# A change to a kernel

A Trainium2 kernel in Tile. Each change is traced through the code before it is run; then its result is given, and at the end why.

## The inputs

From the reference program:

~~~python
D_MODEL = 1024
BATCH = 1
SEQ = 256
DEPTH = 2
HEAD_DIM = 64
D_MIX = D_MODEL
D_FF = 2752
EPS = 1e-6
NEG_INF = -1e30
BLOCK = 128
CONV_CH = D_MODEL // 2
CONV_WIDTH = 31
SWA_Q_HEADS = (D_MIX - CONV_CH) // HEAD_DIM
SWA_KV_HEADS = 2
SWA_GROUP = SWA_Q_HEADS // SWA_KV_HEADS
SWA_WINDOW = 128
EVEN_IN = 2 * CONV_CH + (SWA_Q_HEADS + 2 * SWA_KV_HEADS) * HEAD_DIM
DIL_HEADS = 8
DIL_PAIRS = ((128, 1), (512, 4), (2048, 16))
POOL_CH = D_MIX - DIL_HEADS * HEAD_DIM
POOL_SIZES = (2, 4, 8, 16)
POOL_GROUP = POOL_CH // len(POOL_SIZES)
ODD_IN = 3 * DIL_HEADS * HEAD_DIM + POOL_CH
N_EVEN = (DEPTH + 1) // 2
N_ODD = DEPTH // 2
CTX_LEN = 256
GRID_W = 64
ROPE_THETA = 10000.0
NEG_INF_2 = -1e30
NA_HEADS = 8
NA_WIN_H = 8
NA_WIN_W = 16
DIFF_HEADS = 4
DIFF_QK_DIM = 64
DIFF_V_DIM = 128
DENSE_BLOCK = 128
SWA_Q_HEADS_2 = 16
SWA_KV_HEADS_2 = 4
SWA_BLOCK = 128
PEER_HEADS = 8
PEER_NKEYS = 128
PEER_EXPERTS = PEER_NKEYS * PEER_NKEYS
PEER_QDIM = 256
PEER_TOPK = 16
def setup_inputs(seed=0):
    out = dict(first_inputs(seed))
    for name, value in second_inputs(seed + 1).items():
        if name != "x":
            out[name + "_2"] = value
    return out
def setup_inputs(seed=0):
    import zlib
    import numpy as np
    out = dict(_drawn_inputs(seed))
    spreads = {}
    factors = {'ev_conv_b': 2.997,
     'ev_ln_b': 5.692,
     'ev_q_norm_g': 7.985,
     'ev_k_norm_g': 8.0,
     'ev_sinks': 8.0,
     'od_q_norm_g': 8.0,
     'od_k_norm_g': 8.0,
     'b_mod_2': 3.36,
     'norm1_g_2': 7.694,
     'norm2_g_2': 5.63,
     'na_rpb_2': 8.0,
     'diff_lambda_2': 6.382,
     'diff_subln_g_2': 7.201,
     'swa_sink_2': 8.0}
    for name, (base, spread) in spreads.items():
        noise = np.random.default_rng([zlib.crc32(name.encode()), seed]).standard_normal(out[name].shape)
        drawn = base * np.exp(spread * noise) if base else spread * noise
        out[name] = __import__('jax').numpy.asarray(drawn.astype(out[name].dtype))
    for name, factor in factors.items():
        out[name] = (out[name] * factor).astype(out[name].dtype)
    return out
~~~

## The kernel

This version passes the check below. Parts that the changes do not touch are left out, as marked.

~~~python
import numpy as np
import concourse.bass as bass
import concourse.tile as tile
from concourse import mybir
F = mybir.dt.float32
R = mybir.dt.float32r
I32 = mybir.dt.int32
U32 = mybir.dt.uint32
AF = mybir.ActivationFunctionType
OP = mybir.AluOpType
AX = mybir.AxisListType
PSUM = bass.MemoryType.PSUM
D, S, P, KD = 1024, 256, 128, 8
FF = 2752
FT = (FF + P - 1) // P
EPS = 1e-6
NEG = -1e30
BIG = 3e38
LAM0 = 0.8 - 0.6
NE = 16384
RING0, RING1 = 32, 64
BG = 1000000
ROWS = 2
def _pm(v):
    v = np.asarray(v)
    return np.moveaxis(v.reshape(-1, P), -1, 0)
def _mt(w):
    k, n = w.shape
    return w.reshape(k // P, P, n // P, P).transpose(1, 2, 0, 3).reshape(P, -1)
def _rt(w):
    k, n = w.shape
    return w.reshape(k // P, P, n).transpose(1, 0, 2).reshape(P, -1)
def _pair_cols(w, nh):
    k = w.shape[0]
    return w.reshape(k, 2, nh // 2, 64).transpose(0, 2, 1, 3).reshape(k, nh * 64)
def _gqa_cols(w):
    k = w.shape[0]
    return w.reshape(k, 2, 2, 4, 64).transpose(0, 1, 3, 2, 4).reshape(k, 1024)
VEC = {}
def _vecs(i):
    cols, at = [], 0
    def put(name, a):
        nonlocal at
        a = np.ascontiguousarray(a).reshape(P, -1)
        VEC[name] = (at, a.shape[1])
        at += a.shape[1]
        cols.append(a)
    put("norm_g", _pm(i["norm_g"]))
    put("norm1", _pm(i["norm1_g_2"]))
# ... lines 50 to 62 left out
CON = {}
def _consts():
    cols, at = [], 0
    def put(name, a):
        nonlocal at
        a = np.asarray(a, np.float32).reshape(P, -1)
        CON[name] = (at, a.shape[1])
        at += a.shape[1]
        cols.append(a)
    p = np.arange(P)
    put("ident", np.eye(P))
# ... lines 74 to 92 left out
    put("iota16", np.tile(np.arange(16), (P, 1)))
    put("iota", np.tile(p, (P, 1)))
    return np.concatenate(cols, axis=1)
MSK = ("ev", "odm", "odc", "win")
def _masks():
    d = np.arange(S)[:, None] - np.arange(S)[None, :]
    ev = np.where((d >= 0) & (d < 128), 0.0, NEG)
    c = (((d >= 0) & (d <= 128)) * 1.0 + ((d >= 0) & (d % 4 == 0)) + ((d >= 0) & (d % 16 == 0)))
    odm = np.where(c > 0, 0.0, NEG)
    win = np.where(np.abs(d) <= 128, 0.0, NEG)
    m = np.stack([ev, odm, c, win])
    m = m.reshape(4, 2, P, S).transpose(2, 0, 1, 3).reshape(P, -1)
    cnt = np.stack([1.0 / np.minimum(np.arange(1, S + 1), w) for w in (2, 4, 8, 16)])
    cnt = np.broadcast_to(cnt.reshape(1, -1), (P, 4 * S))
    return np.concatenate([m, cnt], axis=1).astype(np.float32)
def _na_bias(rpb):
    t = np.arange(S)
    r, c = t // 64, t % 64
    cs = np.clip(c - 8, 0, 48)
    dr = r[None, :] - r[:, None] + 7
    dc = c[None, :] - c[:, None] + 15
    ok = (c[None, :] >= cs[:, None]) & (c[None, :] < cs[:, None] + 16)
    b = np.where(ok[None], rpb[:, dr, np.clip(dc, 0, 30)], np.float32(NEG)).astype(rpb.dtype)
    return b.reshape(8, 2, P, S).transpose(2, 0, 1, 3).reshape(P, -1)
def prep(i):
# ... lines 118 to 141 left out
    a["plw"] = i["od_pool_w"][0].transpose(1, 0, 2).reshape(P, -1)
    w = i["w_in_even_2"][0]
    a["e2w"] = np.concatenate([_mt(w[:, :1024]), _rt(w[:, 1024:1536]), _mt(w[:, 1536:2560]), _rt(w[:, 2560:])], axis=1)
    a["e2o"] = _mt(i["w_out_even_2"][0])
    w = i["w_in_odd_2"][0]
    a["o2w"] = np.concatenate([_mt(_gqa_cols(w[:, :1024])), _mt(w[:, 1024:1280]), _rt(w[:, 1280:])], axis=1)
    a["o2o"] = _mt(_gqa_cols(i["w_out_odd_2"][0].T).T)
    a["wmod"] = i["w_mod_2"].reshape(2 * D, 6 * D)
    a["wq"] = np.concatenate([_mt(x) for x in i["peer_wq_2"]])
    k = i["peer_keys_2"]
    a["keys"] = k.reshape(2, 16, P, P).transpose(0, 3, 1, 2).reshape(2 * P, -1)
    a["pu"] = i["peer_u_2"][0]
    a["ut"] = i["peer_u_2"].reshape(2, P, P, KD, P).transpose(0, 4, 2, 3, 1).reshape(2 * P, -1)
    a["pv"] = i["peer_v_2"].reshape(2 * NE, D)
    return {n: np.ascontiguousarray(x) for n, x in a.items()}
class Chain:
    def __init__(self, name, ppool, ps, dma):
        self.name, self.ppool, self.ps, self.dma = name, ppool, ps, dma
        self.cls = {}
    def use(self, pool, **bufs):
        for c, n in bufs.items():
            self.cls[c.strip("_")] = (pool, n)
        return self
class Kern:
    def __init__(self, tc, ap, out, dbg=None):
        self.tc, self.nc, self.ap, self.out, self.dbg = tc, tc.nc, ap, out, dbg or {}
        self.n = 0
    def nm(self, s):
        self.n += 1
        return f"{s}{self.n}"
    def tap(self, name, ap):
        if name in self.dbg:
            self.nc.sync.dma_start(self.dbg[name], ap)
    def const(self, shape, dt=F, name=None):
        return self.cpool.tile(shape, dt, name=name or self.nm("c"))
    def t(self, ch, cls, shape, dt=F):
        n = int(np.prod(shape[1:]))
        lim = {"8": 2048, "4": 1024, "2": 512, "1": 256, "u": 288, "s": 16, "r": 1024, "k": 1024, "x": 1024, "g": 128, "H": 1024, "L": 1024, "a": 256}[cls]
        assert n <= lim, (cls, shape)
        pool, bufs = ch.cls[cls]
        tl = pool.tile([P, lim], dt, name=self.nm(ch.name + cls), tag=ch.name + cls, bufs=bufs)
        v = tl[:, :n]
        if len(shape) == 3:
            v = v.rearrange("p (a b) -> p a b", a=shape[1])
        elif len(shape) == 4:
            v = v.rearrange("p (a b c) -> p a b c", a=shape[1], b=shape[2])
        return v
    def t8(self, ch, dt=F):
        if "8" in ch.cls:
            v = self.t(ch, "8", [P, KD, S], dt)
            return [v[:, k, :] for k in range(KD)]
        v = [self.t(ch, "4", [P, 4, S], dt) for _ in range(2)]
        return [v[k // 4][:, k % 4, :] for k in range(KD)]
    def p(self, ch, n=512):
        tl = ch.ppool.tile([P, 512], F, name=self.nm(ch.name + "p"), tag=ch.name + "p", bufs=ch.ps)
        return tl[:, :n]
    def vec(self, name, i=0, n=1):
        at, _ = VEC[name]
        return self.vt[:, at + i:at + i + n]
    def con(self, name):
        at, n = CON[name]
        return self.ct[:, at:at + n]
    def wt(self, ch, src, rows=P):
        nc = self.nc
        n = src.shape[-1]
        raw = self.t(ch, "r", [P, 1024])
        L = self.t(ch, "L", [P, 1024], R)
        H = self.t(ch, "H", [P, 1024], R)
        f = raw[:rows, :n]
        ch.dma.dma_start(f, src)
        nc.scalar.copy(H[:rows, :n], f)
        nc.vector.tensor_tensor(out=L[:rows, :n], in0=f, in1=H[:rows, :n].bitcast(F), op=OP.subtract)
        return H, L
    def mm3(self, out, w, x, first=True, last=True, skip=False):
        (wh, wl), (xh, xl) = w, x
        mm = self.nc.tensor.matmul
        mm(out, wh, xh, start=first, stop=False, skip_group_check=skip)
        mm(out, wh, xl, start=False, stop=False, skip_group_check=skip)
        mm(out, wl, xh, start=False, stop=last, skip_group_check=skip)
    def split(self, src, H, L, eng=None):
        self.nc.scalar.copy(H, src)
        self.nc.vector.tensor_tensor(out=L, in0=src, in1=H.bitcast(F), op=OP.subtract)
    def mtiles(self, ch, w, ms, x, evac, col0=0, kd=KD):
        xH, xL = x
        ms = list(ms)
        for i in range(0, len(ms), 2):
            grp = ms[i:i + 2]
            ps = self.p(ch)
            for j, m in enumerate(grp):
                c = col0 + m * kd * P
                H, L = self.wt(ch, w[:, c:c + kd * P])
                o = ps[:, j * S:(j + 1) * S]
                for k in range(kd):
                    sl = slice(k * P, (k + 1) * P)
                    self.mm3(o, (H[:, sl], L[:, sl]), (xH[k], xL[k]), k == 0, k == kd - 1)
            for j, m in enumerate(grp):
                evac(m, ps[:, j * S:(j + 1) * S])
    def rtiles(self, ch, w, col0, n, x, evac):
        xH, xL = x
        per = 1024 // n
        pss = [self.p(ch) for _ in range(2)]
        for i in range(KD // per):
            c = col0 + i * 1024
            H, L = self.wt(ch, w[:, c:c + 1024])
            for tt in range(2):
                ts = slice(tt * P, (tt + 1) * P)
                for j in range(per):
                    k = i * per + j
                    sl = slice(j * n, (j + 1) * n)
                    o = pss[tt][:, :n]
                    mm = self.nc.tensor.matmul
                    mm(o, xH[k][:, ts], H[:, sl], start=k == 0, stop=False)
                    mm(o, xL[k][:, ts], H[:, sl], start=False, stop=False)
                    mm(o, xH[k][:, ts], L[:, sl], start=False, stop=k == KD - 1)
        for tt in range(2):
            evac(tt, pss[tt][:, :n])
    def rstd(self, ch, ps, scale):
        nc = self.nc
        n = ps.shape[-1]
        v, r, q = (self.t(ch, "1", [P, n]) for _ in range(3))
        nc.scalar.activation(r, ps, AF.Abs_reciprocal_sqrt, bias=self.eps, scale=scale)
        nc.scalar.activation(v, ps, AF.Identity, bias=self.eps, scale=scale)
        nc.scalar.activation(q, r, AF.Square)
        nc.vector.scalar_tensor_tensor(out=v, in0=v, scalar=-0.5, in1=q, op0=OP.mult, op1=OP.mult)
        nc.vector.scalar_tensor_tensor(out=r, in0=v, scalar=1.5, in1=r, op0=OP.add, op1=OP.mult)
        return r
    def sumsq(self, ch, srcs, w):
        ps = self.p(ch, S)
        for i, s in enumerate(srcs):
            q = self.t(ch, "1", [P, S])
            self.nc.scalar.activation(q, s, AF.Square)
            self.nc.tensor.matmul(ps, w, q, start=i == 0, stop=i == len(srcs) - 1)
        return ps
    def norm(self, ch, x, a, sh=None, keep=False):
        nc = self.nc
        r = self.rstd(ch, self.sumsq(ch, [x[:, k, :] for k in range(KD)], self.con("ones")), 1.0 / D)
        H, L = self.t8(ch, R), self.t8(ch, R)
        h = self.t8(ch) if keep else None
        for k in range(KD):
            t = h[k] if keep else self.t(ch, "1", [P, S])
            nc.vector.scalar_tensor_tensor(out=t, in0=x[:, k, :], scalar=a[:, k:k + 1], in1=r, op0=OP.mult, op1=OP.mult)
            if sh is not None:
                nc.scalar.activation(t, t, AF.Identity, bias=sh[:, k:k + 1])
            self.split(t, H[k], L[k])
        return (H, L, h) if keep else (H, L)
    def axpy(self, x, ps, s):
        self.nc.vector.scalar_tensor_tensor(out=x, in0=ps, scalar=s, in1=x, op0=OP.mult, op1=OP.add)
    def ffn(self, ch, x, fi, a):
# ... lines 290 to 294 left out
        def down(m, rows, gH, gL):
            H, L = self.wt(ch, dn[fi * FF + m * P:fi * FF + m * P + rows, :], rows)
            for j in range(KD):
                o = acc[j // 2][:, (j % 2) * S:(j % 2 + 1) * S]
                sl = slice(j * P, (j + 1) * P)
                self.mm3(o, (H[:rows, sl], L[:rows, sl]), (gH[:rows], gL[:rows]),
                         m == 0 and j % 2 == 0, m == FT - 1 and j % 2 == 1, skip=True)
        for m in range(FT):
            rows = min(P, FF - m * P)
            ps = self.p(ch)
            for g in range(2):
                c = m * 2 * KD * P + g * KD * rows
                H, L = self.wt(ch, gu[fi * P:(fi + 1) * P, c:c + KD * rows])
# ... lines 308 to 321 left out
        for j in range(KD):
            self.axpy(x[:, j, :], acc[j // 2][:, (j % 2) * S:(j % 2 + 1) * S], 0.5)
    def probs(self, ch, q, segs, sink=None, mult=None, causal=False, norm=True):
        nc = self.nc
        ns = len(segs)
        cls = "2" if ns == 1 else "4"
        Pt = self.t(ch, cls, [P, 2, ns * S])
        nm = self.t(ch, "s", [P, 2])
        l = self.t(ch, "s", [P, 4])
        for qt in range(2):
            n = P if causal and qt == 0 else S
            ps = self.p(ch)
            for i, (k, m) in enumerate(segs):
                nc.tensor.matmul(ps[:, i * S:i * S + n], q[:, qt * P:(qt + 1) * P], k[:, :n], start=True, stop=True)
            init = sink if sink is not None else BIG
            b = nm[:, qt:qt + 1]
            sm = {}
            for i, (k, m) in enumerate(segs):
                o = ps[:, i * S:i * S + n]
                if m is None:
                    assert sink is None or i
                    if init is BIG:
                        nc.vector.tensor_reduce(out=b, in_=o, axis=AX.X, op=OP.max, negate=True)
                    else:
                        z = self.t(ch, "s", [P, 1])
                        nc.vector.tensor_reduce(out=z, in_=o, axis=AX.X, op=OP.max, negate=True)
                        nc.vector.tensor_tensor(out=b, in0=z, in1=init, op=OP.min)
                else:
                    sm[i] = self.t(ch, "1", [P, n])
                    nc.vector.tensor_tensor_reduce(out=sm[i], in0=o, in1=m[:, qt, :n], scale=-1.0, scalar=init,
                                                   op0=OP.add, op1=OP.min, accum_out=b)
                init = b
            for i, (k, m) in enumerate(segs):
                o = Pt[:, qt, i * S:i * S + n]
                src, sc = (sm[i], -1.0) if i in sm else (ps[:, i * S:i * S + n], 1.0)
                acc = l[:, 2 * i + qt:2 * i + qt + 1]
                if mult is None:
                    nc.scalar.activation(o, src, AF.Exp, bias=b, scale=sc, accum_out=acc)
                else:
                    nc.scalar.activation(o, src, AF.Exp, bias=b, scale=sc)
                    nc.vector.scalar_tensor_tensor(out=o, in0=o, scalar=1.0, in1=mult[:, qt, :n], op0=OP.mult,
                                                   op1=OP.mult, accum_out=acc)
        lt = l[:, 0:2]
        if ns == 2:
            nc.vector.tensor_tensor(out=lt, in0=lt, in1=l[:, 2:4], op=OP.add)
        if sink is not None:
            e = self.t(ch, "s", [P, 2])
            for qt in range(2):
                nc.scalar.activation(e[:, qt:qt + 1], sink, AF.Exp, bias=nm[:, qt:qt + 1], scale=-1.0)
            nc.vector.tensor_tensor(out=lt, in0=lt, in1=e, op=OP.add)
        r = self.t(ch, "s", [P, 2])
        nc.vector.reciprocal(r, lt)
        if not norm:
            return Pt, r
        for qt in range(2):
            n = P if causal and qt == 0 else ns * S
            nc.vector.tensor_scalar(Pt[:, qt, :n], Pt[:, qt, :n], r[:, qt:qt + 1], None, op0=OP.mult)
        return Pt
    def transP(self, ch, Pt, ns, causal=False):
        nc = self.nc
        out = []
        for i in range(ns):
            ps = self.p(ch)
            sb = self.t(ch, "2", [P, 2, S])
            for st in range(2):
                for qt in range(2):
                    if causal and st == 1 and qt == 0:
                        continue
                    c = i * S + st * P
                    nc.tensor.transpose(ps[:, st * S + qt * P:st * S + (qt + 1) * P], Pt[:, qt, c:c + P], self.con("ident"))
            if causal:
                nc.scalar.copy(sb[:, 0, :], ps[:, :S])
                nc.scalar.copy(sb[:, 1, P:], ps[:, S + P:])
            else:
                nc.scalar.copy(sb.rearrange("p a b -> p (a b)"), ps)
            for st in range(2):
                out.append((sb[:, st, :], 1 if causal and st == 1 else 0))
        return out
    def pv(self, out, pT, vs):
        n = len(pT)
        for i, ((pt, q0), v) in enumerate(zip(pT, vs)):
            self.nc.tensor.matmul(out[:, q0 * P:], v, pt[:, q0 * P:], start=i == 0, stop=i == n - 1)
    def heads(self, ch, specs, oH, oL, tile0):
        for j, pair in enumerate(specs):
            po = self.p(ch, S)
            for s, sp in enumerate(pair):
                Pt = self.probs(ch, sp["q"], sp["segs"], sp.get("sink"), sp.get("mult"), sp.get("causal", False))
                pT = self.transP(ch, Pt, len(sp["segs"]), sp.get("causal", False))
                self.pv(po[s * 64:(s + 1) * 64, :], pT, sp["vs"])
            self.split(po, oH[tile0 + j], oL[tile0 + j])
    def headnorm(self, ch, ps, g, scale=None):
        nc = self.nc
        r = self.rstd(ch, self.sumsq(ch, [ps], self.con("blk")), 1.0 / 64)
        return r
    def bcast_mask(self, ch, i, cls="2"):
        m = self.t(ch, cls, [P, 2, S])
        self.nc.sync.dma_start(m, self.ap["msk"][:, i * 512:(i + 1) * 512].rearrange("p (a b) -> p a b", a=2))
        return m
    def even1(self, ch, x, a):
        nc = self.nc
        W = self.ap["evw"]
        h = self.norm(ch, x, a)
        val, u = {}, {}
        def ev_val(m, ps):
            val[m] = self.t(ch, "1", [P, S])
            nc.scalar.copy(val[m], ps)
        def ev_gate(m, ps):
            g = self.t(ch, "1", [P, S])
            nc.scalar.activation(g, ps, AF.Sigmoid)
            u[m - 4] = self.t(ch, "u", [P, 30 + S])
            nc.gpsimd.memset(u[m - 4][:, :30], 0.0)
            nc.vector.tensor_tensor(out=u[m - 4][:, 30:], in0=val[m - 4], in1=g, op=OP.mult)
        self.mtiles(ch, W, range(0, 4), h, ev_val)
        self.mtiles(ch, W, range(4, 8), h, ev_gate)
        q, kk = {}, {}
        def hn(dst, key, g):
            def f(m, ps):
                r = self.headnorm(ch, ps, g)
                dst[m] = self.t(ch, "1", [P, S])
                nc.vector.scalar_tensor_tensor(out=dst[m], in0=ps, scalar=g, in1=r, op0=OP.mult, op1=OP.mult)
            return f
        gq = self.t(ch, "s", [P, 1])
        nc.vector.tensor_scalar(gq, self.vec("ev_q_norm_g"), 0.125, None, op0=OP.mult)
        self.mtiles(ch, W, [12], h, hn(kk, 0, self.vec("ev_k_norm_g")))
        self.mtiles(ch, W, range(8, 12), h, hn(q, 0, gq))
        v = self.t(ch, "1", [P, 2, P])
        self.rtiles(ch, W, 13 * 1024, P, h, lambda tt, ps: nc.scalar.copy(v[:, tt, :], ps))
        cv = []
        for c in range(4):
            o = self.t(ch, "1", [P, S])
            eng = nc.vector
            w = self.vec("conv_w", c * 31, 31)
            eng.tensor_scalar(o, u[c][:, 0:S], w[:, 0:1], self.vec("conv_b", c), op0=OP.mult, op1=OP.add)
            for j in range(1, 31):
                eng.scalar_tensor_tensor(out=o, in0=u[c][:, j:j + S], scalar=w[:, j:j + 1], in1=o, op0=OP.mult, op1=OP.add)
            cv.append(o)
        oH, oL = self.t8(ch, R), self.t8(ch, R)
        mask = self.bcast_mask(ch, 0)
        specs = []
        for j in range(4):
            pair = []
            for s in range(2):
                hh = j + 4 * s
                b = slice(s * 64, (s + 1) * 64)
                pair.append(dict(q=q[8 + j][b], segs=[(kk[12][b], mask)], vs=[v[:, t, s * 64:(s + 1) * 64] for t in range(2)],
                                 sink=self.nsink[:, hh:hh + 1], causal=True))
            specs.append(pair)
        self.heads(ch, specs, oH, oL, 4)
        ps = self.p(ch, S)
        for c in range(4):
            nc.tensor.matmul(ps, self.con("ones"), cv[c], start=c == 0, stop=c == 3)
        mu = self.t(ch, "1", [P, S])
        nc.scalar.activation(mu, ps, AF.Copy, scale=1.0 / 512)
# ... lines 475 to 477 left out
        for c in range(4):
            nc.vector.tensor_tensor(out=cv[c], in0=cv[c], in1=r, op=OP.mult)
            nc.scalar.activation(cv[c], cv[c], AF.Silu, bias=self.vec("ln_b", c), scale=self.vec("ln_g", c))
            self.split(cv[c], oH[c], oL[c])
        self.mtiles(ch, self.ap["evo"], range(8), (oH, oL), lambda m, ps: self.axpy(x[:, m, :], ps, 1.0))
    def odd1(self, ch, x, a):
        nc = self.nc
        W = self.ap["odw"]
        h = self.norm(ch, x, a)
        q, kk, u = {}, {}, {}
        def hn(dst, g):
            def f(m, ps):
                r = self.headnorm(ch, ps, g)
                dst[m] = self.t(ch, "1", [P, S])
                nc.vector.scalar_tensor_tensor(out=dst[m], in0=ps, scalar=g, in1=r, op0=OP.mult, op1=OP.mult)
            return f
# ... lines 494 to 497 left out
        v = self.t(ch, "4", [P, 2, 512])
        self.rtiles(ch, W, 8192, 512, h, lambda tt, ps: nc.scalar.copy(v[:, tt, :], ps))
        def ev_u(m, ps):
            u[m] = self.t(ch, "1", [P, S])
            nc.scalar.copy(u[m], ps)
        self.mtiles(ch, W, range(4), h, ev_u, col0=12288)
        oH, oL = self.t8(ch, R), self.t8(ch, R)
        mask, mult = self.bcast_mask(ch, 1), self.bcast_mask(ch, 2)
        cnt = self.t(ch, "4", [P, 4, S])
        nc.sync.dma_start(cnt, self.ap["msk"][:, 2048:3072].rearrange("p (a b) -> p a b", a=4))
        specs = []
        for j in range(4):
            pair = []
            for s in range(2):
                b = slice(s * 64, (s + 1) * 64)
                hh = 2 * j + s
                pair.append(dict(q=q[j][b], segs=[(kk[4 + j][b], mask)], mult=mult, causal=True,
                                 vs=[v[:, t, hh * 64:(hh + 1) * 64] for t in range(2)]))
            specs.append(pair)
        self.heads(ch, specs, oH, oL, 0)
        plw = self.wt(ch, self.ap["plw"])
        for g in range(4):
# ... lines 520 to 536 left out
            nc.vector.tensor_scalar(t, ps, self.vec("pool_scale", g), None, op0=OP.mult)
            self.split(t, oH[4 + g], oL[4 + g])
        self.mtiles(ch, self.ap["odo"], range(8), (oH, oL), lambda m, ps: self.axpy(x[:, m, :], ps, 1.0))
    def modsetup(self):
        self.sc = self.const([P, KD, 2])
        self.nc.scalar.activation(self.sc.rearrange("p a b -> p (a b)"), self.vec("c", 0, 16), AF.Silu)
        self.mod = [(self.const([P, 2, 6, KD]), self.const([P, 2, 2, KD])) for _ in range(2)]
    def modulation(self, ch, l):
        nc = self.nc
        mod, ga = self.mod[l]
        for r in range(3):
            ps = self.p(ch)
            for k in range(KD):
                for h in range(2):
# ... lines 551 to 553 left out
                    for j in range(2):
                        q = (2 * h + j) * 32
                        nc.tensor.matmul(ps[q:q + 2, :], self.sc[:, k, :], raw[:, j * 512:(j + 1) * 512], start=k == 0,
                                         stop=k == KD - 1, skip_group_check=True)
            sb = self.t(ch, "2", [P, 512])
            nc.gpsimd.memset(sb, 0.0)
            for j in range(4):
                nc.scalar.copy(sb[32 * j:32 * j + 2, :], ps[32 * j:32 * j + 2, :])
            pt = self.p(ch)
            for i in range(4):
                nc.tensor.transpose(pt[:, i * P:(i + 1) * P], sb[:, i * P:(i + 1) * P], self.con("ident"))
            for t in range(2):
                m = slice(r * 16, (r + 1) * 16)
                nc.vector.tensor_tensor(out=mod[:, t].rearrange("p a b -> p (a b)")[:, m].rearrange("p (j i) -> p j i", j=4),
                                        in0=pt.rearrange("p (i j q) -> p q j i", i=4, j=4)[:, t],
                                        in1=self.vec("b_mod", l * 48 + r * 16, 16).rearrange("p (j i) -> p j i", j=4), op=OP.add)
        for t in range(2):
            for i, (nm, c) in enumerate((("norm1", 1), ("norm2", 4))):
                nc.vector.scalar_tensor_tensor(out=ga[:, t, i], in0=mod[:, t, c], scalar=1.0,
                                               in1=self.vec(nm, l * KD, KD), op0=OP.add, op1=OP.mult)
    def rope(self, ch, ps, cos, sin):
        nc = self.nc
        t0 = self.t(ch, "1", [P, S])
        nc.scalar.copy(t0, ps)
        p2 = self.p(ch, S)
        nc.tensor.matmul(p2, self.con("perm"), t0, start=True, stop=True)
        b = self.t(ch, "1", [P, S])
        nc.vector.tensor_tensor(out=b, in0=p2, in1=self.con(sin), op=OP.mult)
        nc.vector.tensor_tensor(out=t0, in0=t0, in1=self.con(cos), op=OP.mult)
        o = self.t(ch, "1", [P, S])
        nc.vector.tensor_tensor(out=o, in0=t0, in1=b, op=OP.add)
        return o
    def e2_proj(self, ch, h, rope):
        nc = self.nc
        W = self.ap["e2w"]
        d = {}
        kv = None if rope else [self.t(ch, "k", [P, 4, S]) for _ in range(2)]
        def cp(key, scale, dst=None):
            def f(m, ps):
                o = self.t(ch, "1", [P, S]) if dst is None else dst[:, m % 4, :]
                nc.scalar.activation(o, ps, AF.Copy, scale=scale)
                d[key, m % 4] = o
            return f
        def rp(key, c, s):
            def f(m, ps):
                d[key, m % 4] = self.rope(ch, ps, c, s)
            return f
        va, vb = (self.t(ch, "4" if rope else "k", [P, 2, 512]) for _ in range(2))
        self.mtiles(ch, W, range(0, 4), h, cp("qa", 0.125))
        self.mtiles(ch, W, range(4, 8), h, cp("ka", 1.0, kv and kv[0]))
        self.rtiles(ch, W, 8192, 512, h, lambda tt, ps: nc.scalar.copy(va[:, tt, :], ps))
        self.mtiles(ch, W, range(0, 4), h, rp("qb", "cos8", "sin8") if rope else cp("qb", 0.125), col0=12288)
        self.mtiles(ch, W, range(4, 8), h, rp("kb", "cos", "sin") if rope else cp("kb", 1.0, kv[1]),
                    col0=12288)
        self.rtiles(ch, W, 20480, 512, h, lambda tt, ps: nc.scalar.copy(vb[:, tt, :], ps))
        d["va"], d["vb"] = va, vb
        return d
    def e2_attn(self, ch, d, c, x, gate):
        nc = self.nc
        oH, oL = self.t8(ch, R), self.t8(ch, R)
        specs = []
        for j in range(4):
            pair = []
            if c:
                nb = self.t(ch, "4", [P, 2, 2, S])
                nc.sync.dma_start(nb, self.ap["nab"][:, j * 1024:(j + 1) * 1024].rearrange("p (h a b) -> p h a b", h=2, a=2))
            for s in range(2):
                b = slice(s * 64, (s + 1) * 64)
                hh = 2 * j + s
                hs = slice(hh * 64, (hh + 1) * 64)
                segs = [(c["ka", j][b], None)] if c else []
                segs.append((d["ka", j][b], nb[:, s] if c else None))
                vs = ([c["va"][:, t, hs] for t in range(2)] if c else []) + [d["va"][:, t, hs] for t in range(2)]
                pair.append(dict(q=d["qa", j][b], segs=segs, vs=vs))
            self.heads(ch, [pair], oH, oL, j)
        for j in range(4):
            E, r = [], []
            for s in range(2):
                b = slice(s * 64, (s + 1) * 64)
                segs = ([(c["kb", j][b], None)] if c else []) + [(d["kb", j][b], None)]
                e, rr = self.probs2(ch, d["qb", j][b], segs)
                E.append(e)
                r.append(rr)
            ns = len(segs)
            r1 = self.t(ch, "s", [P, 2])
            nc.vector.tensor_scalar(r1, r[1], self.lam, None, op0=OP.mult)
            for qt in range(2):
                nc.vector.tensor_scalar(E[1][:, qt], E[1][:, qt], r1[:, qt:qt + 1], None, op0=OP.mult)
                nc.vector.scalar_tensor_tensor(out=E[0][:, qt], in0=E[0][:, qt], scalar=r[0][:, qt:qt + 1], in1=E[1][:, qt],
                                               op0=OP.mult, op1=OP.subtract)
            pT = self.transP(ch, E[0], ns)
            vsl = slice(j * P, (j + 1) * P)
            vs = ([c["vb"][:, t, vsl] for t in range(2)] if c else []) + [d["vb"][:, t, vsl] for t in range(2)]
            po = self.p(ch, S)
            self.pv(po, pT, vs)
            rr = self.rstd(ch, self.sumsq(ch, [po], self.con("ones")), 1.0 / P)
            t = self.t(ch, "1", [P, S])
            nc.vector.scalar_tensor_tensor(out=t, in0=po, scalar=self.subg, in1=rr, op0=OP.mult, op1=OP.mult)
            self.split(t, oH[4 + j], oL[4 + j])
        self.mtiles(ch, self.ap["e2o"], range(8), (oH, oL), lambda m, ps: self.axpy(x[:, m, :], ps, gate[:, m:m + 1]))
    def probs2(self, ch, q, segs):
        nc = self.nc
        ns = len(segs)
        E = self.t(ch, "2" if ns == 1 else "4", [P, 2, ns * S])
        nm = self.t(ch, "s", [P, 2])
        l = self.t(ch, "s", [P, 2])
        for qt in range(2):
            ps = self.p(ch, ns * S)
            for i, (k, _) in enumerate(segs):
                nc.tensor.matmul(ps[:, i * S:(i + 1) * S], q[:, qt * P:(qt + 1) * P], k, start=True, stop=True)
            b = nm[:, qt:qt + 1]
            nc.vector.tensor_reduce(out=b, in_=ps, axis=AX.X, op=OP.max, negate=True)
            nc.scalar.activation(E[:, qt], ps, AF.Exp, bias=b, accum_out=l[:, qt:qt + 1])
        r = self.t(ch, "s", [P, 2])
        nc.vector.reciprocal(r, l)
        return E, r
    def o2(self, ch, x, hx, hc, gate):
        nc = self.nc
        W = self.ap["o2w"]
        q, kx, kc = {}, {}, {}
        self.mtiles(ch, W, range(8, 10), hc, lambda m, ps: (kc.__setitem__(m - 8, self.t(ch, "1", [P, S])),
                                                          nc.scalar.copy(kc[m - 8], ps)))
        vx = self.t(ch, "2", [P, 2, S])
        vc = self.t(ch, "2", [P, 2, S])
        self.rtiles(ch, W, 10240, S, hc, lambda tt, ps: nc.scalar.copy(vc[:, tt, :], ps))
        self.mtiles(ch, W, range(8, 10), hx, lambda m, ps: kx.__setitem__(m - 8, self.rope(ch, ps, "cos", "sin")))
        self.rtiles(ch, W, 10240, S, hx, lambda tt, ps: nc.scalar.copy(vx[:, tt, :], ps))
        self.mtiles(ch, W, range(0, 8), hx, lambda m, ps: q.__setitem__(m, self.rope(ch, ps, "cos8", "sin8")))
        oH, oL = self.t8(ch, R), self.t8(ch, R)
        mask = self.bcast_mask(ch, 3)
        for j in range(8):
            a = j // 4
            pair = []
            for s in range(2):
                kv = 2 * a + s
                hh = kv * 4 + j % 4
                b = slice(s * 64, (s + 1) * 64)
                ks = slice(kv * 64, (kv + 1) * 64)
                pair.append(dict(q=q[j][b], segs=[(kx[a][b], mask), (kc[a][b], None)], sink=self.nsink[:, 8 + hh:9 + hh],
                                 vs=[vx[:, t, ks] for t in range(2)] + [vc[:, t, ks] for t in range(2)]))
            self.heads(ch, [pair], oH, oL, j)
        self.mtiles(ch, self.ap["o2o"], range(8), (oH, oL), lambda m, ps: self.axpy(x[:, m, :], ps, gate[:, m:m + 1]))
    def route(self, ch, h, layer):
        nc = self.nc
        keys = self.ap["keys"][layer * P:(layer + 1) * P, :]
        W = self.ap["wq"][layer * P:(layer + 1) * P, :]
        sv = [self.t(ch, "1", [P, 16, 16]) for _ in range(2)]
        si = [self.t(ch, "1", [P, 16, 16], U32) for _ in range(2)]
        def top(vals, m8, i8, n=P):
            nc.vector.max(out=m8[:, 0:8], in_=vals)
            nc.vector.max_index(out=i8[:, 0:8], in_max=m8[:, 0:8], in_values=vals)
            nc.vector.match_replace(out=vals, in_to_replace=m8[:, 0:8], in_values=vals, imm_value=-BIG)
            nc.vector.max(out=m8[:, 8:16], in_=vals)
            nc.vector.max_index(out=i8[:, 8:16], in_max=m8[:, 8:16], in_values=vals)
        def ev(m, ps):
            qT = self.t(ch, "1", [P, S])
            nc.scalar.copy(qT, ps)
            ky = self.t(ch, "1", [P, P])
            ch.dma.dma_start(ky, keys[:, m * P:(m + 1) * P])
            pp = self.p(ch, S)
            for tt in range(2):
                nc.tensor.matmul(pp[:, tt * P:(tt + 1) * P], qT[:, tt * P:(tt + 1) * P], ky, start=True, stop=True)
            sc = self.t(ch, "1", [P, 2, P])
            nc.scalar.copy(sc.rearrange("p a b -> p (a b)"), pp)
            for tt in range(2):
                top(sc[:, tt], sv[tt][:, m], si[tt][:, m])
        self.mtiles(ch, W, range(16), h, ev)
        res = []
        io = self.con("iota16")[:, None, :].to_broadcast([P, 16, 16])
        for tt in range(2):
            sif = self.t(ch, "1", [P, 16, 16])
            nc.vector.tensor_copy(sif, si[tt])
            fv = self.t(ch, "1", [P, 8, 16])
            fi = self.t(ch, "1", [P, 8, 16], U32)
            for h2 in range(8):
                cand = self.t(ch, "1", [P, 16, 16])
                nc.vector.tensor_tensor(out=cand, in0=sv[tt][:, 2 * h2, :, None].to_broadcast([P, 16, 16]),
                                        in1=sv[tt][:, 2 * h2 + 1, None, :].to_broadcast([P, 16, 16]), op=OP.add)
                top(cand.rearrange("p a b -> p (a b)"), fv[:, h2], fi[:, h2])
            idx = []
            for side in range(2):
                part = self.t(ch, "1", [P, 8, 16], U32)
                if side == 0:
                    nc.vector.tensor_scalar(part, fi, 4, None, op0=OP.logical_shift_right)
                else:
                    nc.vector.tensor_scalar(part, fi, 15, None, op0=OP.bitwise_and)
                pf = self.t(ch, "1", [P, 8, 16])
                nc.vector.tensor_copy(pf, part)
                out = self.t(ch, "1", [P, 8, 16])
                for h2 in range(8):
                    oh = self.t(ch, "1", [P, 16, 16])
                    nc.vector.tensor_tensor(out=oh, in0=pf[:, h2, :, None].to_broadcast([P, 16, 16]), in1=io, op=OP.is_equal)
                    nc.vector.tensor_tensor(out=oh, in0=oh, in1=sif[:, 2 * h2 + side, None, :].to_broadcast([P, 16, 16]),
                                            op=OP.mult)
                    nc.vector.tensor_reduce(out=out[:, h2], in_=oh, axis=AX.X, op=OP.add)
                idx.append(out)
            g = self.t(ch, "1", [P, 8, 16])
            nc.vector.tensor_tensor(out=g, in0=fv, in1=fv[:, :, 0:1].to_broadcast([P, 8, 16]), op=OP.subtract)
# ... lines 752 to 755 left out
            nc.vector.tensor_tensor(out=g, in0=g, in1=z[:, :, None].to_broadcast([P, 8, 16]), op=OP.mult)
            res.append((idx[0], idx[1], g))
        return res
    def peer_dense(self, ch, x, layer, a, sh, gate, ring):
# ... lines 760 to 764 left out
        for tt in range(2):
            pt = self.p(ch, 3 * P)
            for j in range(3):
                nc.tensor.transpose(pt[:, j * P:(j + 1) * P], res[tt][j].rearrange("p a b -> p (a b)"), self.con("ident"))
            tr = self.t(ch, "2", [P, 3, P])
            nc.scalar.copy(tr.rearrange("p a b -> p (a b)"), pt)
            for c in range(8):
                st = self.t(ch, "8", [P, P, 16])
                for q in range(4):
                    t0 = c * 16 + q * 4
                    A = self.t(ch, "2", [P, 4, P])
                    nc.vector.tensor_tensor(out=A, in0=tr[:, 0, t0:t0 + 4, None].to_broadcast([P, 4, P]),
                                            in1=iota[:, None, :].to_broadcast([P, 4, P]), op=OP.is_equal)
                    B = self.t(ch, "2", [P, 4, P])
                    ps = self.p(ch)
                    for t in range(4):
                        nc.vector.tensor_scalar(B[:, t, :], iota, tr[:, 1, t0 + t:t0 + t + 1], tr[:, 2, t0 + t:t0 + t + 1],
                                                op0=OP.is_equal, op1=OP.mult)
                        nc.tensor.matmul(ps[:, t * P:(t + 1) * P], A[:, t, :], B[:, t, :], start=True, stop=True)
                    nc.scalar.copy(st[:, :, q * 4:(q + 1) * 4].rearrange("p e t -> p t e"),
                                   ps.rearrange("p (t e) -> p t e", t=4))
                k = tt * 8 + c
                nc.scalar.dma_start(gd[:, k, :], st.rearrange("p e t -> p (e t)"))
        ut = self.ap["ut"][layer * P:(layer + 1) * P, :]
        pv = self.ap["pv"][layer * NE:(layer + 1) * NE, :].rearrange("(a b) d -> a b d", b=P)
        acts = {}
        G = None
        acc = None
        for e in range(P + ring):
            if e < P:
                H, L = self.wt(ch, ut[:, e * 1024:(e + 1) * 1024])
# ... lines 796 to 806 left out
            if v % 8 == 0:
                G = self.t(ch, "8", [P, 16, 8, 16])
# ... lines 809 to 816 left out
            H, L = self.wt(ch, pv[:, v, :])
            for j in range(KD):
                sl = slice(j * P, (j + 1) * P)
                self.mm3(acc[j // 2][:, (j % 2) * S:(j % 2 + 1) * S], (H[:, sl], L[:, sl]), (wH, wL),
                         v == 0 and j % 2 == 0, v == P - 1 and j % 2 == 1, skip=True)
        for j in range(KD):
            self.axpy(x[:, j, :], acc[j // 2][:, (j % 2) * S:(j % 2 + 1) * S], gate[:, j:j + 1])
    def gather_route(self, ch, x, layer, a, sh):
        nc = self.nc
        H, L, h32 = self.norm(ch, x, a, sh, keep=True)
        res = self.route(ch, (H, L), layer)
        out = []
        for tt in range(2):
            hr = self.t(ch, "4", [P, 1024])
            for half in range(2):
                ps = self.p(ch)
                for k in range(4):
                    nc.tensor.transpose(ps[:, k * P:(k + 1) * P], h32[half * 4 + k][:, tt * P:(tt + 1) * P], self.con("ident"))
                nc.scalar.copy(hr[:, half * 512:(half + 1) * 512], ps)
            i1, i2, g = res[tt]
# ... lines 837 to 842 left out
            nc.vector.tensor_copy(gg, g.rearrange("p a b -> p (a b)"))
            out.append((hr, idx, gg))
        return out
    def gather(self, ch, x, routes, gate):
        nc = self.nc
        pu, pv = self.ap["pu"], self.ap["pv"]
        for tt, (hr, idx, g) in enumerate(routes):
            act = self.t(ch, "g", [P, P])
            for k in range(P):
# ... lines 852 to 860 left out
            for k in range(P):
                r = self.t(ch, "x", [P, 1024])
                nc.gpsimd.indirect_dma_start(out=r, out_offset=None, in_=pv,
                                             in_offset=bass.IndirectOffsetOnAxis(ap=idx[:, k:k + 1], axis=0))
                if k == 0:
# ... lines 866 to 868 left out
            for half in range(2):
                ps = self.p(ch)
                for k in range(4):
                    kk = half * 4 + k
                    nc.tensor.transpose(ps[:, k * P:(k + 1) * P], acc[:, kk * P:(kk + 1) * P], self.con("ident"))
                for k in range(4):
                    kk = half * 4 + k
                    self.axpy(x[:, kk, tt * P:(tt + 1) * P], ps[:, k * P:(k + 1) * P], gate[:, kk:kk + 1])
    def build(self):
# ... lines 878 to 881 left out
        def late(off):
            p0 = tc.cur_priority
            tc.cur_priority = p0 + off
            yield
            tc.cur_priority = p0
        with ExitStack() as es:
            ec = es.enter_context
            sb = lambda n, e=ec: e(tc.tile_pool(name=n, bufs=1))
            self.cpool = sb("const")
            pp = ec(tc.tile_pool(name="ps", bufs=1, space=PSUM))
            dr = ec(tc.tile_pool(name="dram", bufs=1, space=bass.MemoryType.DRAM))
            self.gd = dr.tile([P, 16, 2048], F, name="gd")
            M = Chain("m", pp, 6, nc.sync).use(sb("w"), r=3, H=2, L=2)
            B = Chain("b", pp, 2, nc.gpsimd)
# ... lines 896 to 906 left out
            row = self.const([P, 280], name="row")
            nc.scalar.dma_start(row, bass.AP(tensor=ap["row"].tensor, offset=ap["row"].offset, ap=[[0, P], [1, 280]]))
            self.nsink = self.const([P, 24], name="nsink")
            nc.vector.tensor_scalar(self.nsink, row[:, :24], -1.0, None, op0=OP.mult)
# ... lines 911 to 921 left out
            self.modsetup()
            ng = lambda l, i: self.vec("norm_g", (l * 3 + i) * KD, KD)
            md = lambda l, t, c: self.mod[l][0][:, t, c]
            ga = lambda l, t, i: self.mod[l][1][:, t, i]
            gat = ExitStack()
            B.use(sb("gat", gat.enter_context), _4=6, x=ROWS, g=6, s=12)
            bkv = ExitStack()
            B.use(sb("bkv", bkv.enter_context), k=4)
            with ExitStack() as ph:
# ... lines 931 to 933 left out
                with late(0):
# ... lines 935 to 937 left out
                    if "ctx0" in st:
                        hc = self.norm(B, cx, ga(0, 1, 0), md(0, 1, 0))
                        dc = self.e2_proj(B, hc, False)
                        self.e2_attn(B, dc, None, cx, md(0, 1, 2))
                        self.tap("c_attn", cx)
# ... lines 943 to 964 left out
            with ExitStack() as ph:
                M.use(sb("mA2", ph.enter_context), _8=3, _4=6, _2=6, _1=30, s=12)
                if "x0" in st:
                    hx = self.norm(M, x, ga(0, 0, 0), md(0, 0, 0))
                    dx = self.e2_proj(M, hx, True)
                    self.e2_attn(M, dx, dc, x, md(0, 0, 2))
                    self.tap("x_attn0", x)
# ... lines 972 to 996 left out
ALL = ("ffn0", "even1", "ffn1", "odd1", "ffn3", "mod", "ctx0", "x0", "ctx0p", "x0p", "x1", "x1p")
def kernel(**inputs):
    import concourse.bacc as _bacc
    from concourse.bass_utils import run_bass_kernel_spmd as _run
    arrays = prep(inputs)
    nc = _bacc.Bacc("TRN2", target_bir_lowering=False, num_devices=1)
    ap = {n: nc.dram_tensor("in_" + n, a.shape, mybir.dt.from_np(a.dtype), kind="ExternalInput").ap() for n, a in arrays.items()}
    out = nc.dram_tensor("out", (P, KD * S), F, kind="ExternalOutput").ap()
    with tile.TileContext(nc) as tc:
        k = Kern(tc, ap, out)
        k.stages = ALL
# ... lines 1008 to 1012 left out
~~~

## The check

Each version is built for the chip and then run in the instruction-level simulator with its race detector on. The run must end, and the outputs must be finite and agree with the reference within bounds. A version can fail by a data race, a semaphore race, a deadlock, NaN or inf, wrong values, a read of memory that it has not written, or a refusal by the build. The simulator fills memory that was never written with NaN and refuses most reads of bytes that still belong to an earlier tile. Tile gives a tile its slot at its first write; tiles of one tag take their slots in the order in which the code first writes them, while other ready work may be reordered; a deadlock over slots is found when the kernel is built.

## Change 1, to the kernel above

~~~diff
--- before.py
+++ after.py
@@ -193,7 +193,7 @@
         v = [self.t(ch, "4", [P, 4, S], dt) for _ in range(2)]
         return [v[k // 4][:, k % 4, :] for k in range(KD)]
     def p(self, ch, n=512):
-        tl = ch.ppool.tile([P, 512], F, name=self.nm(ch.name + "p"), tag=ch.name + "p", bufs=ch.ps)
+        tl = ch.ppool.tile([P, 512], F, name=self.nm(ch.name + "p"), tag="p", bufs=8)
         return tl[:, :n]
     def vec(self, name, i=0, n=1):
         at, _ = VEC[name]
@@ -402,12 +402,25 @@
         for i, ((pt, q0), v) in enumerate(zip(pT, vs)):
             self.nc.tensor.matmul(out[:, q0 * P:], v, pt[:, q0 * P:], start=i == 0, stop=i == n - 1)
     def heads(self, ch, specs, oH, oL, tile0):
-        for j, pair in enumerate(specs):
+        specs = list(specs)
+        def soft(j):
+            if callable(specs[j]):
+                specs[j] = specs[j]()
+            return [self.probs(ch, sp["q"], sp["segs"], sp.get("sink"), sp.get("mult"), sp.get("causal", False))
+                    for sp in specs[j]]
+        nxt = soft(0)
+        for j in range(len(specs)):
+            Ps, pair = nxt, specs[j]
+            if j + 1 < len(specs):
+                nxt = soft(j + 1)
             po = self.p(ch, S)
-            for s, sp in enumerate(pair):
-                Pt = self.probs(ch, sp["q"], sp["segs"], sp.get("sink"), sp.get("mult"), sp.get("causal", False))
-                pT = self.transP(ch, Pt, len(sp["segs"]), sp.get("causal", False))
-                self.pv(po[s * 64:(s + 1) * 64, :], pT, sp["vs"])
+            pTs = [self.transP(ch, Pt, len(sp["segs"]), sp.get("causal", False)) for Pt, sp in zip(Ps, pair)]
+            n = len(pTs[0])
+            for i in range(n):
+                for s, sp in enumerate(pair):
+                    pt, q0 = pTs[s][i]
+                    self.nc.tensor.matmul(po[s * 64:(s + 1) * 64, q0 * P:], sp["vs"][i], pt[:, q0 * P:], start=i == 0,
+                                          stop=i == n - 1, skip_group_check=True)
             self.split(po, oH[tile0 + j], oL[tile0 + j])
     def headnorm(self, ch, ps, g, scale=None):
         nc = self.nc
@@ -612,7 +625,7 @@
         nc = self.nc
         oH, oL = self.t8(ch, R), self.t8(ch, R)
         specs = []
-        for j in range(4):
+        def spec(j):
             pair = []
             if c:
                 nb = self.t(ch, "4", [P, 2, 2, S])
@@ -625,7 +638,8 @@
                 segs.append((d["ka", j][b], nb[:, s] if c else None))
                 vs = ([c["va"][:, t, hs] for t in range(2)] if c else []) + [d["va"][:, t, hs] for t in range(2)]
                 pair.append(dict(q=d["qa", j][b], segs=segs, vs=vs))
-            self.heads(ch, [pair], oH, oL, j)
+            return pair
+        self.heads(ch, [lambda j=j: spec(j) for j in range(4)], oH, oL, 0)
         for j in range(4):
             E, r = [], []
             for s in range(2):
@@ -681,6 +695,7 @@
         self.mtiles(ch, W, range(0, 8), hx, lambda m, ps: q.__setitem__(m, self.rope(ch, ps, "cos8", "sin8")))
         oH, oL = self.t8(ch, R), self.t8(ch, R)
         mask = self.bcast_mask(ch, 3)
+        specs = []
         for j in range(8):
             a = j // 4
             pair = []
@@ -691,7 +706,8 @@
                 ks = slice(kv * 64, (kv + 1) * 64)
                 pair.append(dict(q=q[j][b], segs=[(kx[a][b], mask), (kc[a][b], None)], sink=self.nsink[:, 8 + hh:9 + hh],
                                  vs=[vx[:, t, ks] for t in range(2)] + [vc[:, t, ks] for t in range(2)]))
-            self.heads(ch, [pair], oH, oL, j)
+            specs.append(pair)
+        self.heads(ch, specs, oH, oL, 0)
         self.mtiles(ch, self.ap["o2o"], range(8), (oH, oL), lambda m, ps: self.axpy(x[:, m, :], ps, gate[:, m:m + 1]))
     def route(self, ch, h, layer):
         nc = self.nc
~~~

### Trace

1. Hunks in diff order.
 - `p`: every PSUM tile of chains M and B now takes `tag="p", bufs=8`. It was one tag of 6 (M) and one of 2 (B). Shape stays `[P, 512]` F.
 - `heads`: `specs` may hold callables. `soft(j+1)` is issued before pair j is transposed. Both heads' `transP` precede the value matmuls, which interleave s=0 and s=1 on `po` with `skip_group_check=True`. Tags "p", "2", "4", "1", "s".
 - `e2_attn`: the loop becomes `spec(j)`, called lazily. One `heads` call with `tile0=0`. Tag "4" (`nb`).
 - `o2`: eight pairs collected, then one `heads` call with `tile0=0`.

2. PSUM space. One tile is 512 x 4 = 2048 bytes, which is one bank. Eight slots make 8 banks, and 6 + 2 made 8 before. PSUM has 8 banks of 2 KiB per partition, so the space is the same.

3. Can sharing one tag between M and B deadlock? First writes within a tag follow code order. Take the earliest unfinished instruction X in code order. If X lacks a slot, every holder of that tag was first written earlier and still has an accessor after X. A deadlock therefore needs more tiles live in code order than there are slots.
 - For "p", `mtiles` holds 1, plus `evac` temporaries. `rtiles` holds 2. `down` and the dense output hold four accumulators (`acc[j // 2]`, j to 7) plus a projection tile or so.
 - In `heads`, read in code order, `probs` uses one `ps` at a time, `po` is first written after `transP`, and `transP` uses one at a time.
 - All of this is below 8. The accumulator allocation lines are left out, but the indexing gives four. B code and M code follow each other rather than interleave inside a function. The shared tag may delay one chain, but by this count it makes no cycle.

4. Indices. `e2_attn` formerly called `heads(..., j)` with a one-pair list, so it wrote `oH[j+0]`. Now `tile0=0` with j = 0..3 writes `oH[0..3]`. In `o2`, j = 0..7 writes `oH[0..7]`, the same tiles. `lambda j=j: spec(j)` binds its own j. `spec` returns `pair`, and `specs[j] = specs[j]()` stores it, so `pair = specs[j]` on the next trip is a list. On the trip for j = 3, `if j + 1 < len(specs)` is false and `Ps = nxt` still names pair 3. `Ps, pair = nxt, specs[j]` is read before `nxt` is replaced. Nothing shifts by one.

5. Accumulation flags. The order on `po` is (i0,s0) start, (i0,s1) start, (i1,s0), (i1,s1), and so on. Does the start of s=1 clear the bits of s=0? The Trainium skill (PSUM page) says a first matmul clears the whole bank, but only on the 32-partition quadrants it writes. s=0 writes partitions 0–63 (quadrants 0, 1) and s=1 writes 64–127 (quadrants 2, 3). The groups are independent.
 - Causal case: i=0 has q0=0, starts and covers 256 columns. i=1 has q0=1 and adds to columns 128–255. Columns 0–127 need only i=0, because the later keys are masked. `n` is 2 for one segment and 4 for two, equal to `len(vs)`.

6. PE write collisions. Both value matmuls contract over all 128 rows and differ by column half of the array. The Trainium skill (PSUM page) allows different column tiles in one bank on disjoint partitions. The score matmuls with K=64 at base 0 and base 64 are different row tiles, but each `probs` call takes its own `self.p(ch)`, so two live ones are in different banks. Reuse of a bank follows the earlier tile's readers.

7. Tag "4" in `x0`, where `_4=6`. `va` and `vb` take "4" because `rope` is true, and both are live through all of `heads`. Pair 0 adds `nb0`, Pt0a, Pt0b, making 5. `soft(1)` adds `nb1`, the sixth slot. Pt1a needs `nb0` free; its last reader is the score reduce of Pt0b, already issued, so it frees. At Pt1b the live set is `va, vb, Pt0a, Pt0b, nb1, Pt1a` = 6, and Pt1b is the seventh. Code order therefore exceeds the slots. Is this a cycle?

8. Following it: the blocked instruction is the first `AF.Exp` into Pt1b. What frees a slot is `transP(Pt0a)`: PE transposes that read Pt0a, already normalised, and write PSUM.
 - Tag "p" order before them: Pt1b's score tiles for qt=0 and qt=1, whose matmuls do not touch Pt1b. Then come the two transpose tiles of head a. That is 4 of 8 slots.
 - The transposes need no "s", "1" or "4" slot, so they are ready while the Exp waits. When they finish, Pt0a is released and Pt1b takes its slot. `nb2` then waits for `nb1` or Pt0b, and Pt0b frees the same way.
 - Pair 2 repeats the pattern. At the last pair there is no `soft`, so pressure falls. Since other ready work may be reordered, there is no cycle.

9. Tag "2" in `x0`, `_2=6`: `transP` with ns=2 gives 2 tiles per head, 4 for the pair, and Pt is in "4". This fits.

10. Tag "2" in `o2`: `vx`, `vc` and the mask hold 3, and the pair's transposes now need 4 at once instead of 2. The bufs of that phase are left out. Tried with three free slots (six in all): a0, a1, b0 are written and b1 waits. (i0,s0), (i0,s1), (i1,s0) read only a0 and b0, after which a0 is free and b1 goes in. `po` is first written after b1's transpose PSUM tile, which needs no "2" slot. It proceeds.

11. Tag "2" with ns=1 (`ctx0`, `even1`, `odd1`): Pt and the transposed tile share the tag, in order Pt0a, Pt0b, Pt1a, Pt1b, sb0a, sb0b.
 - With three free slots: the transposes of Pt0a and Pt0b need PSUM only, so Pt1b and then sb0a get slots. (i0,s0) writes `po`. After `soft(2)`'s four score tiles, Pt1a can be transposed and frees a slot for sb0b. PSUM peak: T0b, po, 4 scores, T1a = 7.
 - With only two free slots, Pt1a and Pt1b would hold both, sb0a would wait on T1a, and T1a would wait on `po`, which needs sb0a: a cycle. In `odd1` two masks are also held. The pool lines for these phases are left out, so neither case can be established.

12. Tags "s" and "1". In code order `nm`, `l`, `z`, `e`, `r` and `sm` all end inside one `probs`, since `norm` is done there. Nothing is carried across `soft` but Pt. Twelve "s" slots are enough in the printed phases.

13. First-write and NaN check. The causal `transP` skips the block st=1, qt=0 and copies only `sb[:, 1, P:]`; the matmul reads `pt[:, P:]` for q0=1. Causal Pt is read only on 0–127 for qt=0. The interleaving keeps those slices. `nb` is written by its DMA in `spec` before `soft` reads it.

14. Weighing. Flags, indices and banks close on printed lines. The riskiest new access is the first write of Pt1b in `x0`, the seventh "4" tile on six slots. It closes on the transposes of Pt0a, which need only PSUM slots, of which four of eight are in use. What remains is a slot cycle on "2" in a phase whose pool sizes are not printed. The forecast is a pass, with deadlock as the main alternative.

Verdict before the run: it passes the check (chance of passing: 71 in 100).

### Result

The version passed the check.

## Why change 1 passed

A near version deadlocked:

~~~text
DeadlockException: Deadlock detected!
Tile mH3314_18799 (needed by I-18801, InstTensorCopy from kernel.py::212) is waiting for a slot of tag 'mH' of pool 'w' (bufs=2); all of that tag's slots are held by mH3307_18736, mH3310_18766.
Tile m43108_18101 (needed by I-18110, InstActivation from kernel.py::359) is waiting for a slot of tag 'm4' of pool 'mA2' (bufs=6); all of that tag's slots are held by m42976_17361, m42977_17362, m43104_18093, m43105_18095, m43106_18097, m43107_18099.
Tile mr3322_18890 (needed by I-18893, InstDMACopy from kernel.py::211) is waiting for a slot of tag 'mr' of pool 'w' (bufs=3); all of that tag's slots are held by mr3312_18797, mr3315_18827, mr3319_18860.
[cut]
~~~

From that version to this one:

~~~diff
--- before.py
+++ after.py
@@ -403,10 +403,13 @@
             self.nc.tensor.matmul(out[:, q0 * P:], v, pt[:, q0 * P:], start=i == 0, stop=i == n - 1)
     def heads(self, ch, specs, oH, oL, tile0):
+        specs = list(specs)
         def soft(j):
+            if callable(specs[j]):
+                specs[j] = specs[j]()
             return [self.probs(ch, sp["q"], sp["segs"], sp.get("sink"), sp.get("mult"), sp.get("causal", False))
                     for sp in specs[j]]
         nxt = soft(0)
-        for j, pair in enumerate(specs):
-            Ps = nxt
+        for j in range(len(specs)):
+            Ps, pair = nxt, specs[j]
             if j + 1 < len(specs):
                 nxt = soft(j + 1)
@@ -623,6 +626,5 @@
         oH, oL = self.t8(ch, R), self.t8(ch, R)
         specs = []
-        specs = []
-        for j in range(4):
+        def spec(j):
             pair = []
             if c:
@@ -637,6 +639,6 @@
                 vs = ([c["va"][:, t, hs] for t in range(2)] if c else []) + [d["va"][:, t, hs] for t in range(2)]
                 pair.append(dict(q=d["qa", j][b], segs=segs, vs=vs))
-            specs.append(pair)
-        self.heads(ch, specs, oH, oL, 0)
+            return pair
+        self.heads(ch, [lambda j=j: spec(j) for j in range(4)], oH, oL, 0)
         for j in range(4):
             E, r = [], []
~~~

The tightest place on the printed lines is tag `4` of `mA2`, given as `_4=6`. In `x0`, `va` and `vb` hold two slots throughout `heads`. What keeps it right is `[lambda j=j: spec(j) for j in range(4)]` with `specs[j] = specs[j]()`: the `nb` of pair j+1 is first written only when `soft(j + 1)` starts. At the second P tile of pair 1 the six slots hold `va`, `vb`, both P tiles of pair 0, `nb` of pair 1 and the first P tile of pair 1. The transposes of pair 0 are ready by then and need only PSUM slots, so a slot comes free.

The near version filled `specs` first, so four `nb` loads preceded every P tile: 2 + 4 = 6. The message lists six holders of `m4`: m42976, m42977 (likely `va`, `vb`) and m43104 to m43107 (likely the four `nb`). The waiter m43108, needed by InstActivation I-18110, is likely pair 0's first P tile at its `AF.Exp`.

The first `nb` cannot free early. The blocked Exp also first-writes `l` through `accum_out`, and the second head's `nm` follows `l` in tag `s`. By the stated rule that a tag's first writes keep code order, the second head's `nb` reads wait too. The `mH` and `mr` waits are likely knock-on.

On a chip. No chip run of this version is shown, and a pass in the simulator leaves that open.

The trace in hindsight. The forecast was right. Steps 7 and 8 decided it: the lazy `nb`, the seventh `4` tile on six slots, and its release by transposes that need only PSUM. The recounts hold: 6 live, 4 of 8 banks in step 8, 7 banks in step 11. Step 8 names only one release: the bias reads of pair 1's second head need score banks, `nm` and `sm` and no P tile, so `nb` of pair 1 can free as well.

Steps 10 and 11 rested on pool sizes that are left out, and step 3 on accumulator lines left out; the pass settles that none of these made a slot cycle in this build. No run shown is known to have the two free slots of step 11's cycle. The trace did not say that building the pairs eagerly would fill tag `4`; the near version's message shows that.

To carry over. When a loop that loads a tile per trip is split into building a list and then consuming it, count the tiles of that tag first-written before the first consumer, together with the long-lived ones, against the tag's bufs.
